# A change to a kernel

A Trainium2 kernel in raw Bass. Each change is traced through the code before it is run; then its result is given, and at the end why.

## The inputs

From the reference program:

~~~python
D_MODEL = 1024
BATCH = 1
SEQ = 256
DEPTH = 2
MEM_TOKENS = 256
HEAD_DIM = 64
ROPE_THETA = 500000.0
PARTIAL_ROT = HEAD_DIM // 4
Q_BLOCK = 128
RMS_EPS = 1e-6
LN_EPS = 1e-5
DSA_HEADS = 8
DSA_TOPK = 256
IDX_HEADS = 4
IDX_DIM = 64
MLA_HEADS = 8
MLA_Q_RANK = 384
MLA_KV_RANK = 256
MLA_NOPE = 64
MLA_ROPE = 32
MLA_V = 64
DIFF_HEADS = 4
DIFF_DIM = 64
SGU_CHUNK = 128
SGU_GROUPS = 8
SGU_WIDTH = 512
MEM_HEADS = 4
MEM_DIM = 128
N_BRANCH = 5
BRANCH_WIDTH = 512
SPLIT_SIZES = (
    DSA_HEADS * HEAD_DIM, HEAD_DIM, HEAD_DIM,
    IDX_HEADS * IDX_DIM, IDX_DIM, IDX_HEADS,
    MLA_Q_RANK, MLA_KV_RANK, MLA_ROPE,
    2 * DIFF_HEADS * DIFF_DIM, 2 * DIFF_HEADS * DIFF_DIM, DIFF_HEADS * 2 * DIFF_DIM,
    SGU_WIDTH, SGU_WIDTH,
    MEM_HEADS * MEM_DIM,
    N_BRANCH * BRANCH_WIDTH,
    N_BRANCH * D_MODEL,
)
IN_WIDTH = sum(SPLIT_SIZES)
DEPTH_2 = 1
D_MIX = D_MODEL
GLA_HEADS = 4
GLA_DV = (D_MIX // 2) // GLA_HEADS
GLA_DK = GLA_DV // 2
GLA_GATE_RANK = 16
def setup_inputs(seed=0):
    out = dict(first_inputs(seed))
    for name, value in second_inputs(seed + 1).items():
        if name != "x":
            out[name + "_2"] = value
    return out
def setup_inputs(seed=0):
    import zlib
    import numpy as np
    out = dict(_drawn_inputs(seed))
    spreads = {}
    factors = {'mla_q_norm_g': 8.0,
     'mla_kv_norm_g': 3.812,
     'diff_norm_g': 6.499,
     'sgu_ln_g': 7.255,
     'sgu_ln_b': 7.552,
     'sgu_b': 5.286,
     'mem_norm_g': 8.0,
     'b_gla_gate_2': 3.174,
     'g_gla_out_2': 3.339}
    for name, (base, spread) in spreads.items():
        noise = np.random.default_rng([zlib.crc32(name.encode()), seed]).standard_normal(out[name].shape)
        drawn = base * np.exp(spread * noise) if base else spread * noise
        out[name] = __import__('jax').numpy.asarray(drawn.astype(out[name].dtype))
    for name, factor in factors.items():
        out[name] = (out[name] * factor).astype(out[name].dtype)
    return out
~~~

## The kernel

This version passes the check below. Parts that the changes do not touch are left out, as marked.

~~~python
from contextlib import ExitStack
import numpy as np
import concourse.bass as bass
from concourse import mybir
F32 = mybir.dt.float32
F32R = mybir.dt.float32r
BF16 = mybir.dt.bfloat16
I32 = mybir.dt.int32
ALU = mybir.AluOpType
ACT = mybir.ActivationFunctionType
AX_X = mybir.AxisListType.X
P = 128
TILES = 2
TOK = P * TILES
BANK = 512
# ... lines 16 to 23 left out
COL = dict(zip(NAMES, np.concatenate([[0], np.cumsum(WIDTHS)[:-1]]).tolist()))
# ... lines 25 to 38 left out
class Steps:
    def __init__(self, eng, sem):
        self.eng, self.sem, self.n = eng, sem, 0
    def did(self, ins):
        self.n += 1
        return ins.then_inc(self.sem, 1)
    def settle(self):
        if self.n:
            self.eng.wait_ge(self.sem, self.n)
def rsqrt(v, st, y, x, t, scale, eps):
    st.settle()
    st.did(v.tensor_scalar(x, x, scale, eps, ALU.mult, ALU.add))
    st.settle()
    st.did(v.tensor_scalar(y.bitcast(I32), x.bitcast(I32), -0.5, MAGIC, ALU.mult, ALU.add))
    for _ in range(3):
        st.settle()
        st.did(v.scalar_tensor_tensor(t, y, -0.5, y, ALU.mult, ALU.mult))
        st.settle()
        st.did(v.tensor_tensor(t, t, x, ALU.mult))
        st.settle()
        st.did(v.scalar_tensor_tensor(y, t, 1.5, y, ALU.add, ALU.mult))
def unit(name, lhs, kc, src, n, pair=None, opens=True, closes=True):
    x = Record()
    x.name, x.lhs, x.kc, x.src, x.n, x.pair, x.opens, x.closes = name, lhs, kc, src, n, pair, opens, closes
    return x
def step(name, kind, after=(), before=None, narrow=False, j=0, kc=0, src=None, dst=None, gain=None, gain_ready=None, shift=None,
         scale=1.0, w=P, rows=P, b="", t=0, g=0, r=0, i=0, n=0, heads=()):
    s = Record()
    s.name, s.kind, s.after, s.before, s.narrow, s.j, s.kc, s.src, s.dst = name, kind, after, before, narrow, j, kc, src, dst
    s.gain, s.gain_ready, s.shift, s.scale, s.w, s.rows, s.b, s.t, s.g = gain, gain_ready, shift, scale, w, rows, b, t, g
# ... lines 69 to 76 left out
        begin, placed, at, load, closed = {}, {"start": 0}, {}, {}, {}
# ... lines 78 to 109 left out
        self.bank, self.seq, count, uses = {}, {}, {}, [0] * AUX
# ... lines 111 to 135 left out
def load_ahead(m, sp, w, free):
    for i in range(RAW_SLOTS):
        free(i)
        sp.dma_start(m.raw[:, i, :].rearrange("p (k n) -> p k n", n=512),
                     w[2 * i * P:2 * (i + 1) * P, 0:512].rearrange("(k p) n -> p k n", p=P)).then_inc(m.ahead_in, 16)
    sp.wait_ge(m.ahead_in, 16 * RAW_SLOTS)
def split_high(m, act, plan, s):
# ... lines 143 to 147 left out
    act.activation(m.wh[:, s.i % SPLIT_SLOTS, 0:w], m.raw[:, s.i % RAW_SLOTS, 0:w], ACT.Copy).then_inc(m.hi_ready, 1)
# ... lines 149 to 199 left out
def turn_blocks(m, pe, k, blocks, ready):
    take_bank(m, pe, k)
    for r in ready:
        pe.wait_ge(*r)
    for i, src in enumerate(blocks):
        last = pe.transpose(m.aux[0:src.shape[-1], k.bank, i * P:(i + 1) * P], src, m.ident[:, :])
    last.then_inc(m.aux_ready, 1)
def split_cols(s, m):
    return 2 * s.j, min(2, s.kc - 2 * s.j)
def split_blocks(s, m):
    k0, kn = split_cols(s, m)
    return [s.src(t)[:, (k0 + i) * P:(k0 + i + 1) * P] for i in range(kn) for t in range(TILES)]
def split_hi(m, act, plan, s):
# ... lines 213 to 216 left out
        last = act.activation(hi[:, k0:k0 + kn, :], m.aux[:, k.bank, 0:kn * TOK].rearrange("p (k n) -> p k n", n=TOK), ACT.Copy)
    else:
        if s.gain_ready:
            act.wait_ge(*s.gain_ready)
        for i in range(kn):
            last = act.activation(hi[:, k0 + i, :], m.aux[:, k.bank, i * TOK:(i + 1) * TOK], ACT.Copy,
                                  scale=s.gain[:, k0 + i:k0 + i + 1])
# ... lines 224 to 229 left out
        last = dve.tensor_tensor(lo[:, k0:k0 + kn, :], m.aux[:, k.bank, 0:kn * TOK].rearrange("p (k n) -> p k n", n=TOK),
                                 hi[:, k0:k0 + kn, :].bitcast(F32), ALU.subtract)
# ... lines 232 to 237 left out
def mean_square(dve, st, stats, out, src, width):
    n = -(-width // BANK)
    w = width // n
    for t in range(TILES):
        for c in range(n):
            st.did(dve.bn_stats(stats[:, t, c, :], src(t)[:, c * w:(c + 1) * w]))
    st.settle()
    for t in range(TILES):
        st.did(dve.bn_aggr(stats[:, t, 2, 0:2], stats[:, t, 0:n, :]))
    st.settle()
    mean = stats[:, :, 2, 0]
    st.did(dve.tensor_tensor(out, mean, mean, ALU.mult))
    st.settle()
    st.did(dve.tensor_tensor(out, out, stats[:, :, 2, 1], ALU.add))
def norm_stats(m, dve, st, col, after=None):
    st.settle()
    for c in range(2):
        st.did(dve.bn_stats(m.stats[:, 0, c, :], m.h[:, 0, c * BANK:(c + 1) * BANK]))
    st.settle()
    st.did(dve.bn_aggr(m.stats[:, 0, 2, 0:2], m.stats[:, 0, 0:2, :]))
    st.settle()
    mean = m.stats[:, 0, 2, 0:1]
    st.did(dve.scalar_tensor_tensor(m.ms[:, col:col + 1], mean, mean, m.stats[:, 0, 2, 1:2], ALU.mult, ALU.add))
    dve.wait_ge(*after)
    rsqrt(dve, st, m.rs[:, col:col + 2], m.ms[:, col:col + 2], m.nt[:, col:col + 2], 1.0, 1e-6)
    st.settle()
def square_tile(m, act, col):
    act.activation(m.mixed[:, 1, :], m.h[:, 1, :], ACT.Square, scale=1.0 / 32, accum_out=m.ms[:, col + 1:col + 2])\
       .then_inc(m.squared, 1)
def setup_block(nc, m, x, mem, positions, mem_norm_g, c, rel_bias, buckets, mem_w_kv):
    def mem_src(t):
        return m.mixed[:, t, :]
    steps = [step(f"mem{j}", "split", j=j, kc=8, src=mem_src, dst="mem", gain=m.gain, gain_ready=(m.small_in, 32)) for j in range(4)]
    plan = Plan([], steps)
    with nc.Block() as block:
        @block.sync
        def _(sp):
            sp.dma_start(m.pos_i[:, :], positions.rearrange("o (t p) -> p (o t)", p=P)).then_inc(m.pos_in, 16)
            sp.dma_start(m.mixed[:, :, :], mem[0].rearrange("(t p) d -> p t d", p=P)).then_inc(m.mem_in, 16)
# ... lines 277 to 285 left out
            sp.wait_ge(m.pos_in, 16)
            sp.wait_ge(m.bias_in, 16)
        @block.gpsimd
        def _(pool):
# ... lines 290 to 308 left out
            pool.wait_ge(m.pos_in, 16)
# ... lines 310 to 317 left out
            for out, quarter in ((m.sin_in, 0.0), (m.cos_in, 0.25)):
                st.did(pool.tensor_scalar(k, a, float(1.0 / (2 * np.pi)), quarter, ALU.mult, ALU.add))
                st.settle()
                st.did(pool.tensor_scalar(k, k, big, None, ALU.add))
# ... lines 322 to 324 left out
                src = a
                for part in TWO_PI_PARTS:
                    st.did(pool.tensor_scalar(m.product[:, :, :], k, -part, None, ALU.mult))
                    st.settle()
                    st.did(pool.tensor_tensor(out[:, :, :], m.product[:, :, :], src, ALU.add))
                    st.settle()
                    src = out[:, :, :]
                if quarter:
                    st.did(pool.tensor_scalar(out[:, :, :], out[:, :, :], float(np.pi / 2), None, ALU.add))
                    st.settle()
                for op, turn in ((ALU.is_gt, -1.0), (ALU.is_lt, 1.0)):
                    st.did(pool.tensor_scalar(k, out[:, :, :], -turn * PI_BELOW, turn * float(np.float32(2 * np.pi)), op, ALU.mult))
                    st.settle()
                    st.did(pool.tensor_tensor(out[:, :, :], out[:, :, :], k, ALU.add))
                    st.settle()
                pool.tensor_scalar(out[:, :, :], out[:, :, :], PI_BELOW, -PI_BELOW, ALU.min, ALU.max).then_inc(m.angles, 1)
        @block.vector
        def _(dve):
            st = Steps(dve, m.dve_step)
# ... lines 344 to 356 stand in the diff
            st.settle()
            st.did(dve.tensor_scalar(m.c_silu[:, :], m.c_tanh, 0.5, None, ALU.mult))
# ... lines 359 to 364 stand in the diff
            act.activation(m.c_tanh, m.c_col, ACT.Tanh, scale=0.5).then_inc(m.gate_tanh, 1)
            act.wait_ge(m.angles, 2)
            n0, n1 = 8, 16
            for (c, s_, lo, n) in ((m.cos_p, m.sin_p, 0, n0), (m.cos_m, m.sin_m, n0, n1)):
                for half in range(2):
                    act.activation(c[:, :, half * n:half * n + n], m.cos_in[:, :, lo:lo + n], ACT.Sin)
                    act.activation(s_[:, :, half * n:half * n + n], m.sin_in[:, :, lo:lo + n], ACT.Sin,
                                   scale=-1.0 if half == 0 else 1.0)
            for _, s in plan.order:
                split_hi(m, act, plan, s)
            act.wait_ge(m.aux_ready, 5)
            act.activation(m.bias_out, m.aux[0:MOBA_HEADS, 0, 0:REL], ACT.Copy).then_inc(m.bias_rows_ready, 1)
        @block.tensor
# ... lines 378 to 384 stand in the diff
            pe.matmul(m.aux[0:MOBA_HEADS, 0, 0:REL], m.rel_bias, m.buckets, start=True, stop=True).then_inc(m.aux_ready, 1)
def layer_units(m, l, w_in, mem_w_kv, mla_w_uq, mla_w_ukv, w_branch, w_out):
    def part(w, col, n):
        return lambda k0, kn: w[k0 * P:(k0 + kn) * P, col:col + n].rearrange("(k p) n -> p k n", p=P)
    def inw(name, col, n):
        return unit(name, "x", 8, part(w_in[l], col, n), n)
    us = [unit("memk", "mem", 8, part(mem_w_kv[l], 0, 512), 512), unit("memv", "mem", 8, part(mem_w_kv[l], 512, 512), 512)]
# ... lines 392 to 426 left out
def layer_steps(m):
    def region(name, n=512):
        return lambda t: m.proj[:, t, COL[name]:COL[name] + n]
    def split(name, kc, src, dst, after, before, gain=None, gain_ready=None):
        return [step(f"{name}{j}", "split", after=after, before=before, j=j, kc=kc, src=src, dst=dst, gain=gain,
                     gain_ready=gain_ready) for j in range(-(-kc // 2))]
    def turn(name, n, src, w, dst, rows, after, scale=1.0):
        return [step(f"{name}{j}", "turn", after=after, j=j, src=src, w=w, dst=dst, rows=rows, scale=scale)
# ... lines 435 to 441 left out
    s += split("x", 8, lambda t: m.mixed[:, t, :], "x", [("norm_x", 3)], "u_sv", m.gain, (m.small_in, 16))
    s += turn("memk", 4, lambda t: m.memk[:, t, :], P, m.k["e"], P, [("memk", 1), ("x3", 0)])
    s += [step(f"sgu_norm{i}", "sgu_norm", after=[("u_sv", i)], i=i) for i in range(3)]
    s += [step(f"sgu_z{t}", "sgu_z", after=[("u_su", 1)], t=t) for t in range(TILES)]
    s += turn("eq", 4, region("eq"), P, m.q["e"], P, [("u_eq", 1)], scale=float(P) ** -0.5)
    s += attention_steps("e", lambda t: [("eq1", 1)], 2)
    s += [step("rope_d", "rope", after=[("u_dk", 0)])]
    s += turn("dq", 4, region("dq"), P, m.q["c"], P, [("u_dk", 3)], scale=0.125)
# ... lines 450 to 453 left out
    s += turn("aq", 4, region("aq"), P, m.q["a"], P, [("u_p1", 3), ("v_e10", 0)], scale=0.125)
# ... lines 455 to 464 left out
    s += turn("bq", 8, lambda t: m.proj[:, t, COL["su"]:COL["su"] + 768], 96, m.q["b"], 96, [("ukv1", 3), ("diff_mix2", 0)], scale=96.0 ** -0.5)
# ... lines 466 to 501 left out
        last = act.activation(m.pexp[:, n % PEXP, i * w:(i + 1) * w], m.aux[:, k.bank, i * w:(i + 1) * w], ACT.Exp,
                              bias=m.neg_max[:, 4 * n + i:4 * n + i + 1], accum_out=m.sums[s.b][:, s.t, h:h + 1])
    last.then_inc(m.aux_done[k.bank], 1)
def keep_probs(m, act, plan, s):
# ... lines 506 to 509 left out
    act.activation(m.pt[:, hs, 0:c, :], m.aux[:, k.bank, :].rearrange("p (h c n) -> p h c n", c=c, n=P),
                   ACT.Copy).then_inc(m.aux_done[k.bank], 1)
# ... lines 512 to 520 left out
def layer_block(nc, m, l, weights, small, w_ada, mem_w_next):
    (norm_g, mla_q_norm_g, mla_kv_norm_g, diff_lambda, diff_norm_g, sgu_ln_g, sgu_ln_b, sgu_w, sgu_b) = small
    plan = Plan(layer_units(m, l, *weights), layer_steps(m), rate=1, ahead=RAW_SLOTS)
# ... lines 524 to 530 left out
    OUT = {"a": "aq", "b": "cq", "c": "dq", "d": "su", "e": "eq"}
    seen = []
# ... lines 533 to 559 left out
    with nc.Block() as block:
        @block.sync
        def _(sp):
            parts = w_ada[0].rearrange("k (l n) -> l k n", l=m.depth)[l]
            for s in plan.slabs:
                load_slab(m, sp, plan, s)
                i = (s.i - 8) // 2
                if s.i % 2 == 0 and 0 <= i < 8 * m.ada_parts:
                    if i:
                        sp.wait_ge(m.ada_used, i)
# ... lines 570 to 574 left out
        def _(pe):
            pe.wait_ge(m.consts, 1)
            for kind, s in plan.order:
                if kind == "slab":
                    multiply(m, pe, plan, s, lhs_ready(s))
                elif kind == "ada_sum":
                    k = plan.bank[s.name]
                    take_bank(m, pe, k)
                    pe.wait_ge(m.ada_used, 8 * s.i + 8)
# ... lines 584 to 591 left out
                elif kind == "turn":
# ... lines 593 to 598 left out
                    turn_blocks(m, pe, plan.bank[s.name], blocks, ready)
                elif kind == "sgu_w":
                    turn_blocks(m, pe, plan.bank[s.name], [m.sgu_raw[:, 4 * s.j + i, :] for i in range(4)], [(m.sgu_in, 16)])
# ... lines 602 to 640 left out
                elif kind == "value":
# ... lines 642 to 647 left out
                    if s.b == "e":
                        pe.wait_ge(*unit_is_done(m, plan, "memv"))
# ... lines 650 to 656 left out
        def _(act):
# ... lines 658 to 670 left out
            for kind, s in plan.order:
                if kind == "slab":
                    if s.i + LEAD < len(plan.slabs):
                        split_high(m, act, plan, plan.slabs[s.i + LEAD])
                    if s.i < len(loads):
                        dst, src, sem_ = loads[s.i]
                        act.dma_start(dst, src).then_inc(sem_, 16)
                elif kind == "norm_x":
                    square_tile(m, act, 0)
                elif kind == "evac":
                    src = m.pairs[s.pair][:, :, 0:s.n]
                    done = m.dense_done[s.pair]
# ... lines 683 to 690 stand in the diff
                            c = 512 * int(s.name[3]) if s.name[:3] == "u_p" else COL[s.name[2:]]
                            dst = m.proj[:, :, c:c + s.n]
                        act.activation(dst, src, ACT.Copy).then_inc(done, 1)
                    elif s.name[:3] == "ukv":
                        act.wait_ge(m.slab_used, plan.last_slab[s.name] + 1)
                        h0 = 4 * int(s.name[3])
                        for t in range(TILES):
                            heads = m.pairs[s.pair][:, t, :].rearrange("p (h d) -> p h d", d=128)
                            kf = m.kfull[:, t, :].rearrange("p (h d) -> p h d", d=96)
                            act.activation(kf[:, h0:h0 + 4, 0:64], heads[:, :, 0:64], ACT.Copy)
                            vv = m.vb[:, t, :].rearrange("p (h d) -> p h d", d=64)
                            last = act.activation(vv[:, h0:h0 + 4, :], heads[:, :, 64:128], ACT.Copy)
                        last.then_inc(done, 1)
                    elif s.name[:5] == "gate_":
                        act.wait_ge(m.slab_used, plan.last_slab[s.name] + 1)
                        act.activation(m.th[:, :, :], src, ACT.Tanh, scale=0.5).then_inc(m.gate_tanh, 1)
                    elif s.name[:5] == "merge":
# ... lines 708 to 711 left out
                        act.activation(m.sg[:, :, :], src, ACT.Tanh, scale=0.5).then_inc(done, 1)
                elif kind == "split":
                    split_hi(m, act, plan, s)
                elif kind == "turn":
# ... lines 716 to 719 left out
                    act.activation(s.dst[:, 2 * s.j:2 * s.j + 2, :],
                                   m.aux[0:s.rows, k.bank, :].rearrange("p (k n) -> p k n", n=TOK), ACT.Copy,
                                   scale=s.scale).then_inc(m.aux_done[k.bank], 1)
# ... lines 723 to 726 left out
                elif kind == "ada_sum":
                    k = plan.bank[s.name]
                    act.wait_ge(m.aux_ready, k.n + 1)
                    act.activation(m.ada[:, bass.ds(l, 1), 4 * s.i:4 * s.i + 4], m.aux[:, k.bank, 0:4].unsqueeze(1), ACT.Copy)\
# ... lines 731 to 737 left out
        def _(pool):
            st = Steps(pool, m.pool_step)
            def rotate(x, heads, half, cos, sin, last_inc):
# ... lines 741 to 750 left out
                ins = pool.tensor_tensor(x, x, r, ALU.add)
# ... lines 752 to 757 left out
            for kind, s in plan.order:
                if kind == "ada":
                    chunk = s.i % 8
                    pool.wait_ge(m.ada_in, 16 * s.i + 16)
                    if chunk == 0:
                        if s.i:
                            pool.wait_ge(m.aux_ready, plan.bank[f"ada_sum{s.i // 8 - 1}"].n + 1)
                        pool.tensor_scalar(m.ada_acc[:, :], m.ada_w[:, :], m.c_silu[:, 0:1], None, ALU.mult).then_inc(m.ada_used, 1)
                    else:
                        st.did(pool.tensor_scalar(m.ada_w[:, :], m.ada_w[:, :], m.c_silu[:, chunk:chunk + 1], None, ALU.mult))
                        st.settle()
                        pool.wait_ge(m.ada_used, s.i)
                        pool.tensor_tensor(m.ada_acc[:, :], m.ada_acc[:, :], m.ada_w[:, :], ALU.add).then_inc(m.ada_used, 1)
                if kind != "rope":
                    continue
# ... lines 773 to 801 left out
        def _(dve):
# ... lines 803 to 820 left out
            def choose(t, part):
# ... lines 822 to 826 left out
                src = work if part else sc
                for _ in range(2):
# ... lines 829 to 832 left out
                    src = work
# ... lines 834 to 842 left out
            for kind, s in plan.order:
# ... lines 844 to 846 left out
                elif kind == "norm_x":
# ... lines 848 to 850 left out
                    last.then_inc(m.normed, 1)
# ... lines 852 to 882 left out
                if kind == "sgu_z":
# ... lines 884 to 887 left out
                    dve.tensor_tensor(z.rearrange("p (g d) -> p g d", d=64), m.aux[:, k.bank, :].rearrange("p (g d) -> p g d", d=64),
                                      m.sgu_bias[:, :].unsqueeze(2).to_broadcast([P, 8, 64]), ALU.add).then_inc(m.aux_done[k.bank], 1)
# ... lines 890 to 912 left out
                elif kind == "value":
# ... lines 914 to 917 left out
                    if s.b != "c":
                        dst = m.proj[:, s.t, COL[OUT[s.b]]:COL[OUT[s.b]] + 512].rearrange("p (h d) -> p h d", d=d)
                        dve.tensor_tensor(dst, bank, inv.unsqueeze(2).to_broadcast([P, n, d]), ALU.mult)\
                           .then_inc(m.aux_done[k.bank], 1)
                    else:
                        dst = m.diff_o[:, s.t, :, :, :][:, s.g, :, :]
# ... lines 924 to 926 left out
                        if s.g == 0 and s.t == 0:
# ... lines 928 to 933 left out
                            dve.tensor_reduce(m.lam[:, 0:2], pr[:, :, 0, :], AX_X, ALU.add).then_inc(m.lam_ready, 1)
# ... lines 935 to 961 left out
                if kind == "gate":
# ... lines 963 to 966 left out
                    dve.scalar_tensor_tensor(m.th[:, :, :], m.th[:, :, :], 1.0, g, ALU.add, ALU.mult).then_inc(m.dense_done[u], 1)
# ... lines 968 to 979 left out
                elif kind == "evac" and s.name[:4] == "out_":
                    i, u = outs.index(s.name), s.pair
                    src = m.pairs[u]
# ... lines 983 to 985 left out
                    dve.scalar_tensor_tensor(m.sg[:, :, :], m.sg[:, :, :], 1.0, src, ALU.add, ALU.mult).then_inc(m.dense_done[u], 1)
# ... lines 987 to 989 left out
                    else:
                        dve.wait_ge(m.mixed_up, i - 1)
                        dve.scalar_tensor_tensor(mx, m.sg[:, :, :], 0.5, mx, ALU.mult, ALU.add).then_inc(m.mixed_up, 1)
                elif kind == "evac" and s.name[:3] == "res":
                    c = 512 * int(s.name[3])
                    dve.wait_ge(m.slab_used, plan.last_slab[s.name] + 1)
                    dve.tensor_tensor(m.h[:, :, c:c + 512], m.h[:, :, c:c + 512], m.pairs[s.pair],
                                      ALU.add).then_inc(m.dense_done[s.pair], 1)
# ... lines 998 to 1020 left out
    def part(w, col, n, row=0):
# ... lines 1022 to 1038 left out
def second_steps(m):
    def split(name, kc, src, dst, after, before, scale=None, shift=None, narrow=False):
        return [step(f"{name}{j}", "shifted" if scale is not None else "split", after=after, before=before, j=j, kc=kc, src=src,
                     dst=dst, gain=scale, shift=shift, gain_ready=None, narrow=narrow) for j in range(-(-kc // 2))]
    def turn(name, n, src, dst, after, scale=1.0):
# ... lines 1044 to 1053 left out
    for n, src, dst in (("qa", m.qa, m.qa_t), ("ka", m.ka, m.ka_t), ("qb", m.qb, m.qb_t)):
# ... lines 1055 to 1067 left out
def second_block(nc, m, weights, small, out):
    (final_norm_g, b_ada, g_mix, w_gla_gate, b_gla_gate, g_gla_out, g_mlp, g_final) = small
    plan = Plan(second_units(*weights), second_steps(m), rate=2)
# ... lines 1071 to 1075 left out
    seen = []
# ... lines 1077 to 1087 left out
    with nc.Block() as block:
        @block.sync
        def _(sp):
            ada = [m.ada_row[i * 1024:(i + 1) * 1024] for i in range(6)]
            sp.dma_start(m.row_pt, final_norm_g.partition_broadcast(P)).then_inc(m.small_in2, 16)
            for dst, src in ((m.ada_bias, b_ada[0]), (m.g_mix, g_mix[0]), (m.g_mlp, g_mlp[0])):
                sp.dma_start(dst, src.rearrange("(k p) -> p k", p=P)).then_inc(m.small_in, 16)
            for s in plan.slabs:
# ... lines 1096 to 1102 left out
                if s.last and s.unit.name == "w_mk":
                    sp.wait_ge(*aux_is_done(m, plan, "ada_rows"))
                    sp.dma_start(m.ada_row.rearrange("(k p) -> k p", p=P), m.ada_t).then_inc(m.gates_out, 16)
                if s.last and s.unit.name == "w_mv":
                    sp.wait_ge(m.gates_out, 16)
                    sp.dma_start(m.gate_a, ada[2].partition_broadcast(P)).then_inc(m.gates_in, 16)
                    sp.dma_start(m.gate_m, ada[5].partition_broadcast(P)).then_inc(m.gates_in, 16)
                if s.last and s.unit.name == "y11":
                    sp.wait_ge(m.aux_ready, plan.bank["v_m10"].n + 1)
                    sp.dma_start(m.row_pt, g_final.partition_broadcast(P)).then_inc(m.sgu_in, 16)
            for sem_, n in ((m.small_in, 48), (m.small_in3, 32), (m.small_in4, 16), (m.bias_in, 16), (m.sgu_in, 16)):
                sp.wait_ge(sem_, n)
            for t in range(TILES):
                sp.wait_ge(m.out_ready, 1 + t)
                sp.dma_start(out[0, t * P:(t + 1) * P, :], m.mixed[:, t, :]).then_inc(m.mem_in, 16)
            sp.wait_ge(m.mem_in, 16 * TILES)
        @block.tensor
        def _(pe):
            pe.wait_ge(m.consts, 1)
            for kind, s in plan.order:
# ... lines 1123 to 1154 left out
                elif kind == "gla_sum":
                    take_bank(m, pe, k)
                    pe.wait_ge(m.gla_log, 5)
                    pe.wait_ge(m.tables, 4)
# ... lines 1159 to 1236 left out
        def _(act):
            square_tile(m, act, 0)
            def norm(n, ready):
                act.wait_ge(*ready)
                square_tile(m, act, 2 * n)
                act.wait_ge(m.normed, n)
                act.activation(m.mixed[:, 1, :], m.h[:, 1, :], ACT.Copy, scale=m.rs[:, 2 * n + 1:2 * n + 2]).then_inc(m.normed_act, 1)
            for kind, s in plan.order:
# ... lines 1245 to 1252 left out
                elif kind == "norm_m":
                    norm(2, (m.h_ready, 2))
                elif kind == "evac" and s.name == "w_gr":
                    act.wait_ge(m.slab_used, plan.last_slab[s.name] + 1)
                    act.activation(m.th[:, :, :], m.pairs[s.pair], ACT.Tanh, scale=0.5).then_inc(m.gate_tanh, 1)
                elif kind == "evac" and s.name[:2] == "w_":
                    act.wait_ge(m.slab_used, plan.last_slab[s.name] + 1)
                    c = COL_2[s.name[2:]]
                    act.activation(m.proj_2[:, :, c:c + s.n], m.pairs[s.pair][:, :, 0:s.n], ACT.Copy).then_inc(m.dense_done[s.pair], 1)
                elif kind == "evac" and s.name[:2] == "up":
                    j = int(s.name[2])
                    act.wait_ge(m.slab_used, plan.last_slab[s.name] + 1)
                    if j:
                        act.wait_ge(m.hidden, 2 * j)
                    act.activation(m.th[:, :, :], m.pairs[2], ACT.Relu).then_inc(m.dense_done[2], 1)
                    act.wait_ge(m.gated, j + 1)
                    act.activation(m.lhs[f"hid{j % 2}"][0], m.hid, ACT.Copy).then_inc(m.hidden, 1)
                elif kind == "split":
                    split_hi(m, act, plan, s)
                elif kind == "shifted":
# ... lines 1273 to 1275 left out
                    for i in range(kn):
                        last = act.activation(m.lhs[s.dst][0][:, k0 + i, :], m.aux[:, k.bank, i * TOK:(i + 1) * TOK], ACT.Identity,
                                              scale=s.gain[:, k0 + i:k0 + i + 1], bias=s.shift[:, k0 + i:k0 + i + 1])
                    last.then_inc(m.shifted_hi, 1)
                elif kind == "turn":
                    act.wait_ge(m.aux_ready, k.n + 1)
                    act.activation(s.dst[:, 2 * s.j:2 * s.j + 2, :], m.aux[:, k.bank, :].rearrange("p (k n) -> p k n", n=TOK), ACT.Copy,
                                   scale=s.scale).then_inc(m.aux_done[k.bank], 1)
                elif kind == "ada_rows":
                    act.wait_ge(m.aux_ready, k.n + 1)
                    act.activation(m.ada_t, m.aux[0:48, k.bank, 0:P], ACT.Copy).then_inc(m.aux_done[k.bank], 1)
                elif kind == "turn_gg":
                    act.wait_ge(m.aux_ready, k.n + 1)
                    act.activation(m.gg_t, m.aux[0:GATE_RANK, k.bank, 0:TOK], ACT.Copy).then_inc(m.aux_done[k.bank], 1)
# ... lines 1290 to 1294 left out
                elif kind == "gla_sum":
                    act.wait_ge(m.aux_ready, k.n + 1)
                    bank = m.aux[:, k.bank, :].rearrange("p (t n) -> p t n", t=TILES)
                    if s.i == 0:
                        act.activation(m.ka, bank, ACT.Exp, scale=-1.0)
# ... lines 1300 to 1303 left out
                elif kind == "inner":
                    act.wait_ge(m.aux_ready, k.n + 1)
                    act.activation(m.inner[:, s.r, :, :], m.aux[:, k.bank, :].rearrange("p (b n) -> p b n", n=P), ACT.Copy)\
# ... lines 1307 to 1311 left out
            act.wait_ge(m.h_ready, 4)
            square_tile(m, act, 6)
        @block.gpsimd
        def _(pool):
# ... lines 1316 to 1329 left out
            st.did(pool.memset(m.chunk_ones[64:P, 1:2], 1.0))
            st.settle()
            st.did(pool.memset(m.from_start[0:64, 64:P], 0.0))
            st.did(pool.memset(m.to_end[64:P, 0:64], 0.0))
            st.settle()
            for q in range(4):
# ... lines 1336 to 1341 stand in the diff
                                          pattern=[[0, 4], [1, P]], channel_multiplier=-1))
            st.settle()
            pool.memset(m.inner[0:64, :, :, 64:P], 0.0).then_inc(m.masked, 1)
        @block.vector
        def _(dve):
            st = Steps(dve, m.dve_step)
            def norm(n):
                norm_stats(m, dve, st, 2 * n, (m.squared, n + 1))
                dve.tensor_scalar(m.mixed[:, 0, :], m.h[:, 0, :], m.rs[:, 2 * n:2 * n + 1], None, ALU.mult).then_inc(m.normed, 1)
            for kind, s in plan.order:
                k = plan.bank.get(s.name) if kind not in ("slab", "evac") else None
                if kind == "slab":
# ... lines 1354 to 1366 stand in the diff
                    for scale, g in ((m.scale_a, m.g_mix), (m.scale_m, m.g_mlp)):
                        last = dve.scalar_tensor_tensor(scale, scale, 1.0, g, ALU.add, ALU.mult)
                    last.then_inc(m.scaled, 1)
                    dve.wait_ge(m.scaled, 1)
                elif kind == "first_lows":
                    for i in range(LEAD):
                        split_low(m, dve, plan.slabs[i])
                elif kind == "norm_m":
                    norm(2)
                elif kind == "split":
                    split_lo(m, dve, plan, s)
                elif kind == "shifted":
                    k0, kn = split_cols(s, m)
                    tmp, (hi, lo) = m.shift_tmp[:, s.j % 2, :, :], m.lhs[s.dst]
# ... lines 1381 to 1387 left out
                    for i in range(kn):
                        last = dve.tensor_scalar(lo[:, k0 + i, :], tmp[:, i, :], s.shift[:, k0 + i:k0 + i + 1], None, ALU.add)
                    last.then_inc(m.aux_done[k.bank], 1)
                elif kind == "gla_z":
                    dve.wait_ge(m.aux_ready, k.n + 1)
                    z, e = m.log_decay, m.th[:, 0, :].rearrange("p (t n) -> p t n", t=TILES)
                    dve.tensor_tensor(z, m.aux[:, k.bank, :].rearrange("p (t n) -> p t n", t=TILES),
                                      m.b_gate.unsqueeze(1).to_broadcast([P, TILES, 256]), ALU.add).then_inc(m.aux_done[k.bank], 1)
# ... lines 1396 to 1398 left out
                    dve.tensor_scalar(e, e, 1.0, None, ALU.add).then_inc(m.gla_log, 1)
# ... lines 1400 to 1402 left out
                    dve.scalar_tensor_tensor(z, e, -1.0 / GLA_TAU, z, ALU.mult, ALU.add).then_inc(m.gla_log, 1)
# ... lines 1404 to 1410 left out
                elif kind == "state":
# ... lines 1412 to 1417 left out
                    for r in range(2):
# ... lines 1419 to 1421 left out
                        else:
                            for p in range(2):
                                d = 2 * (2 * (s.n // 2) + p) + s.n % 2
                                last = dve.scalar_tensor_tensor(m.state[rows(r), s.n, p, :], m.state[rows(r), s.n - 1, p, :],
                                                                m.decay[rows(r), d:d + 1], new[:, p, :], ALU.mult, ALU.add)
                    last.then_inc(m.aux_done[k.bank], 1)
                elif kind == "gla_o":
                    dve.wait_ge(m.aux_ready, k.n + 1)
                    o = m.mixed[:, s.t, 0:512].rearrange("p (b r d) -> p b r d", b=2, r=2)[:, :, s.r, :]
                    dve.tensor_copy(o, m.aux[:, k.bank, 0:256].rearrange("p (b d) -> p b d", b=2)).then_inc(m.aux_done[k.bank], 1)
                elif kind == "gla_norm":
                    u = plan.unit["w_gr"].pair
                    dve.wait_ge(m.gate_tanh, 1)
                    dve.scalar_tensor_tensor(m.th[:, :, :], m.th[:, :, :], 1.0, m.pairs[u], ALU.add, ALU.mult).then_inc(m.dense_done[u], 1)
# ... lines 1436 to 1438 left out
                    o = m.mixed[:, :, 0:512].rearrange("p t (h d) -> p t h d", d=128)
# ... lines 1440 to 1442 left out
                    st.did(dve.tensor_reduce(m.ms[:, 8:16].rearrange("p (t h) -> p t h", t=TILES), sq, AX_X, ALU.add))
                    rsqrt(dve, st, m.rs[:, 8:16], m.ms[:, 8:16], m.nt[:, 8:16], 1.0 / 128, 1e-6)
                    st.settle()
                    r = m.rs[:, 8:16].rearrange("p (t h) -> p t h", t=TILES)
# ... lines 1447 to 1449 left out
                    o = m.mixed[:, :, 0:512]
# ... lines 1451 to 1456 left out
                elif kind == "value":
                    inv = inverse_sums(m, dve, st, plan, att, s)
                    dve.wait_ge(m.aux_ready, k.n + 1)
                    dve.tensor_tensor(m.mixed[:, s.t, 512:1024].rearrange("p (h d) -> p h d", d=64),
                                      m.aux[:, k.bank, :].rearrange("p (h d) -> p h d", d=64),
                                      inv.unsqueeze(2).to_broadcast([P, 8, 64]), ALU.mult).then_inc(m.aux_done[k.bank], 1)
                elif kind == "evac" and s.closes and s.name[:2] in ("y1", "do"):
                    c = 512 * int(s.name[-1])
# ... lines 1465 to 1470 stand in the diff
                    dve.wait_ge(*unit_is_done(m, plan, s.name))
                    st.settle()
                    dve.tensor_tensor(m.h[:, :, c:c + 512], m.h[:, :, c:c + 512], m.th[:, :, :], ALU.add).then_inc(m.h_ready, 1)
                    dve.wait_ge(m.h_ready, (2 if s.name[0] == "d" else 0) + int(s.name[-1]) + 1)
                elif kind == "evac" and s.name[:2] == "up":
# ... lines 1476 to 1478 left out
                    dve.wait_ge(m.hidden, 2 * j + 1)
                    hi, lo = m.lhs[f"hid{j % 2}"]
                    dve.tensor_tensor(lo, m.hid, hi.bitcast(F32), ALU.subtract).then_inc(m.hidden, 1)
            norm_stats(m, dve, st, 6, (m.squared, 4))
            dve.wait_ge(m.sgu_in, 16)
            for t in range(TILES):
                dve.scalar_tensor_tensor(m.mixed[:, t, :], m.h[:, t, :], m.rs[:, 6 + t:7 + t], m.row_pt, ALU.mult, ALU.mult)\
                   .then_inc(m.out_ready, 1)
def allocate(nc, ctx, depth):
    def sb(name, shape, dt=F32):
        return ctx.enter_context(nc.sbuf_tensor("b_" + name, shape, dt))
    def sem(name):
        return ctx.enter_context(nc.semaphore(name))
    m = Record()
    m.depth = depth
    m.raw = sb("raw", [P, RAW_SLOTS, SLAB])
    m.wh = sb("wh", [P, SPLIT_SLOTS, SLAB], F32R)
    m.wl = sb("wl", [P, SPLIT_SLOTS, SLAB], F32R)
    xh, xl = sb("xh", [P, 8, TOK], F32R), sb("xl", [P, 8, TOK], F32R)
    mh, ml = sb("mh", [P, 8, TOK], F32R), sb("ml", [P, 8, TOK], F32R)
    gh, gl = sb("gh", [P, 4, TOK], F32R), sb("gl", [P, 4, TOK], F32R)
# ... lines 1500 to 1502 left out
    m.ada_w, m.ada_acc = sb("ada_w", [P, 512]), sb("ada_acc", [P, 512])
    m.h = sb("h", [P, TILES, 1024])
    m.proj = sb("proj", [P, TILES, PROJ])
    kv = sb("kv", [P, 2560])
    m.memk = kv[:, 0:1024].rearrange("p (t n) -> p t n", t=TILES)
    m.memv = kv[:, 1024:2048].rearrange("p (t n) -> p t n", t=TILES)
    m.kfull = kv[:, 0:1536].rearrange("p (t n) -> p t n", t=TILES)
    m.vb = kv[:, 1536:2560].rearrange("p (t n) -> p t n", t=TILES)
    m.qk_a = sb("qk_a", [P, 8, TOK])
    m.qk_b = sb("qk_b", [P, 16, TOK])
    pt = sb("pt", [P, 8 * 2 * P])
    m.pt = pt[:, :].rearrange("p (h c n) -> p h c n", h=8, c=2)
    m.sgu_raw = pt[:, 0:1024].rearrange("p (g j) -> p g j", g=8)
    m.pexp = sb("pexp", [P, PEXP, BANK])
    m.th = sb("th", [P, TILES, 512])
    m.sgu_g, m.sgu_be = m.th[:, 0, :], m.th[:, 1, :]
    m.sg = sb("sg", [P, TILES, 512])
    m.sgu_t = m.sg[:, :, :].rearrange("p t n -> p (t n)").rearrange("p (g i) -> p g i", i=P)
    m.mixed = sb("mixed", [P, TILES, 1024])
# ... lines 1522 to 1524 left out
    m.unchosen = sb("unchosen", [P, TILES, TOK], BF16)
    m.ident = sb("ident", [P, P])
    m.neg_ident = sb("neg_ident", [P, P], BF16)
    m.later = sb("later", [P, TOK], BF16)
    m.later_neg = sb("later_neg", [P, P])
    m.upto = sb("upto", [P, P])
    m.kk = sb("kk", [P, TILES, 2 * P])
    m.rot = m.proj[:, :, COL["sv"] + 256:COL["sv"] + 512]
    m.diff_g = sb("diff_g", [P, P])
    m.lam_in = sb("lam_in", [P, 256])
    small = sb("small", [P, 441])
    at = [0]
# ... lines 1537 to 1545 left out
    m.stats = cut(36, TILES, 3, 6)
    m.ms, m.rs, m.nt = cut(16), cut(16), cut(16)
    m.sgu_bias, m.wi, m.best = cut(8), cut(8, TILES, 4), cut(8)
    m.sums = {b: cut(16, TILES, 8) for b in "abce"}
    m.sums["m"] = m.sums["a"]
    m.inv = cut(16, TILES, 8)
    m.neg_max = cut(4 * 22)
# ... lines 1553 to 1559 stand in the diff
    m.ada_bias = m.pexp[:, 0, 0:48]
    cols = m.ada[:, :, :].rearrange("p l n -> p (l n)")
    m.shift_a, m.scale_a, m.shift_m, m.scale_m = (cols[:, 8 * i:8 * i + 8] for i in (0, 1, 3, 4))
    m.ada_cols = cols
    m.sin_m = small2[:, 0:64].rearrange("p (t n) -> p t n", t=TILES)
    n = 24
# ... lines 1566 to 1569 left out
    m.pos_i = small2[:, 64:66].bitcast(I32)
    m.dense = ctx.enter_context(nc.psum_tensor("dense", [P, 4, BANK], F32))
    m.aux = ctx.enter_context(nc.psum_tensor("aux", [P, AUX, BANK], F32))
# ... lines 1573 to 1587 left out
    m.row_pt = pt[:, 0:1024]
# ... lines 1589 to 1595 left out
    m.consts = sem("consts")
    m.arrived = [sem(f"arrived{i}") for i in range(RAW_SLOTS)]
    m.dense_done = [sem(f"dense_done{i}") for i in range(3)]
    m.aux_done = [sem(f"aux_done{i}") for i in range(AUX)]
    m.freqs, m.diffed, m.sgu_out, m.hi_ready, m.lo_ready, m.slab_used = (sem(n) for n in ("freqs", "diffed", "sgu_out", "hi_ready", "lo_ready", "slab_used"))
    m.aux_ready, m.turned_hi, m.normed, m.small_in, m.small_in2, m.small_in3 = (sem(n) for n in ("aux_ready", "turned_hi", "normed", "small_in", "small_in2", "small_in3"))
    m.small_in4, m.mem_in, m.sgu_in, m.sgu_normed, m.low_rank, m.roped = (sem(n) for n in ("small_in4", "mem_in", "sgu_in", "sgu_normed", "low_rank", "roped"))
    m.chosen, m.max_ready, m.lam_ready, m.gate_tanh, m.gated, m.mixed_up = (sem(n) for n in ("chosen", "max_ready", "lam_ready", "gate_tanh", "gated", "mixed_up"))
# ... lines 1604 to 1610 stand in the diff
    with ExitStack() as ctx:
        ctx.enter_context(nc.allow_non_contiguous_dma(reason="gains and biases by feature, a few KB"))
        m = allocate(nc, ctx, depth)
        m.q, m.k = {}, {}
        m.lam_inits = [0.8 - 0.6 * float(np.exp(-0.3 * l)) for l in range(depth)]
        setup_block(nc, m, *[ins[n] for n in ("x", "mem", "positions", "mem_norm_g", "c_2", "rel_bias_2", "buckets", "mem_w_kv")])
# ... lines 1617 to 1642 left out
~~~

## The check

Each version is built for the chip and then run in the instruction-level simulator with its race detector on. The run must end, and the outputs must be finite and agree with the reference within bounds. A version can fail by a data race, a semaphore race, a deadlock, NaN or inf, wrong values, a read of memory that it has not written, or a refusal by the build. The simulator fills memory that was never written with NaN and refuses most reads of bytes that still belong to an earlier tile.

## Change 1, to the kernel above

~~~diff
--- before.py
+++ after.py
@@ -344,13 +344,6 @@
             for l, v in enumerate(m.lam_inits):
                 st.did(dve.memset(m.lam_init[:, l:l + 1], v))
                 st.did(dve.memset(m.one_less_lam[:, l:l + 1], 1.0 - v))
-            dve.wait_ge(m.mem_in, 16)
-            mean_square(dve, st, m.stats, m.ms[:, 0:2], mem_src, 1024)
-            rsqrt(dve, st, m.rs[:, 0:2], m.ms[:, 0:2], m.nt[:, 0:2], 1.0, 1e-6)
-            st.settle()
-            for t in range(TILES):
-                last = dve.tensor_scalar(m.mixed[:, t, :], m.mixed[:, t, :], m.rs[:, t:t + 1], None, ALU.mult)
-            last.then_inc(m.normed, 1)
             dve.memset(m.rel_bias[REL_BUCKETS:REL_BUCKETS + 1, :], 1.0).then_inc(m.ones_ready, 1)
             dve.wait_ge(m.gate_tanh, 1)
             st.did(dve.scalar_tensor_tensor(m.c_tanh, m.c_tanh, 1.0, m.c_col, ALU.add, ALU.mult))
@@ -359,6 +352,8 @@
             st.did(dve.memset(m.ones_col[:, :], 1.0))
             for _, s in plan.order:
                 split_lo(m, dve, plan, s)
+            mean_square(dve, st, m.stats, m.ms[:, 0:2], mem_src, 1024)
+            rsqrt(dve, st, m.mem_rs[:, :], m.ms[:, 0:2], m.nt[:, 0:2], 1.0, 1e-6)
         @block.scalar
         def _(act):
             act.wait_ge(m.small_in2, 16)
@@ -378,7 +373,7 @@
         def _(pe):
             pe.wait_ge(m.consts, 1)
             for _, s in plan.order:
-                turn_blocks(m, pe, plan.bank[s.name], split_blocks(s, m), [(m.normed, 1)])
+                turn_blocks(m, pe, plan.bank[s.name], split_blocks(s, m), [(m.mem_in, 16)])
             pe.wait_ge(*aux_is_done(m, plan, "mem0"))
             pe.wait_ge(m.small_in4, 32)
             pe.wait_ge(m.ones_ready, 1)
@@ -683,8 +678,12 @@
                     if s.name[:3] in ("mem", "u_s", "u_e", "u_d", "u_p", "uq0", "uq1"):
                         act.wait_ge(m.slab_used, plan.last_slab[s.name] + 1)
                         if s.name in ("memk", "memv"):
-                            dst = {"memk": m.memk, "memv": m.memv}[s.name][:, :, :]
-                        elif s.name[:2] == "uq":
+                            for t in range(TILES):
+                                last = act.activation({"memk": m.memk, "memv": m.memv}[s.name][:, t, :], src[:, t, :], ACT.Copy,
+                                                      scale=m.mem_rs[:, t:t + 1])
+                            last.then_inc(done, 1)
+                            continue
+                        if s.name[:2] == "uq":
                             c = COL["su"] + 512 * int(s.name[2])
                             dst = m.proj[:, :, c:c + s.n]
                         else:
@@ -1336,6 +1335,10 @@
                 r = slice(32 * q, 32 * q + 32)
                 pool.tensor_scalar(m.from_middle[r, :], (m.from_start if q % 2 else m.to_end)[r, :], 1.0 if q % 2 else -1.0,
                                    None, ALU.mult).then_inc(m.tables, 1)
+            pool.wait_ge(m.normed, 1)
+            pool.wait_ge(m.normed_act, 1)
+            for t in range(TILES):
+                pool.tensor_scalar(m.h[:, t, :], m.h[:, t, :], m.rs[:, t:t + 1], None, ALU.mult).then_inc(m.x_ready, 1)
             for r in range(2):
                 pool.wait_ge(*aux_is_done(m, plan, f"inner{r}"))
                 st.did(pool.affine_select(out=m.inner[:, r, :, :], in_=m.inner[:, r, :, :], compare_op=ALU.is_ge, fill=0.0, base=0,
@@ -1354,13 +1357,34 @@
                     if s.i + LEAD < len(plan.slabs):
                         split_low(m, dve, plan.slabs[s.i + LEAD])
                 elif kind == "norm_in":
-                    norm_stats(m, dve, st, 0, (m.squared, 1))
+                    def squares(col):
+                        for c in range(2):
+                            st.did(dve.bn_stats(m.stats[:, 0, c, :], m.h[:, 0, c * BANK:(c + 1) * BANK]))
+                        st.settle()
+                        st.did(dve.bn_aggr(m.stats[:, 0, 2, 0:2], m.stats[:, 0, 0:2, :]))
+                        st.settle()
+                        mean = m.stats[:, 0, 2, 0:1]
+                        st.did(dve.scalar_tensor_tensor(m.ms[:, col:col + 1], mean, mean, m.stats[:, 0, 2, 1:2], ALU.mult, ALU.add))
+                    squares(0)
+                    dve.wait_ge(m.squared, 1)
                     dve.wait_ge(m.small_in2, 16)
                     for t in (1, 0):
-                        dve.scalar_tensor_tensor(m.h[:, t, :], m.h[:, t, :], m.rs[:, t:t + 1], m.row_pt, ALU.mult, ALU.mult)\
-                           .then_inc(m.scales, 1)
+                        dve.tensor_tensor(m.h[:, t, :], m.h[:, t, :], m.row_pt, ALU.mult).then_inc(m.scales, 1)
+                    st.settle()
+                    st.did(dve.tensor_scalar(m.ms[:, 0:2], m.ms[:, 0:2], 1e-6, None, ALU.add))
                     dve.wait_ge(m.scales, 2)
-                    norm(1)
+                    squares(2)
+                    st.did(dve.reciprocal(m.nt[:, 2:4], m.ms[:, 0:2]))
+                    dve.wait_ge(m.squared, 2)
+                    st.settle()
+                    st.did(dve.tensor_tensor(m.ms[:, 2:4], m.ms[:, 2:4], m.nt[:, 2:4], ALU.mult))
+                    st.settle()
+                    st.did(dve.tensor_scalar(m.ms[:, 2:4], m.ms[:, 2:4], 1e-6, None, ALU.add))
+                    rsqrt(dve, st, m.rs[:, 0:4], m.ms[:, 0:4], m.nt[:, 0:4], 1.0, 0.0)
+                    st.settle()
+                    st.did(dve.tensor_tensor(m.rs[:, 2:4], m.rs[:, 0:2], m.rs[:, 2:4], ALU.mult))
+                    st.settle()
+                    dve.tensor_scalar(m.mixed[:, 0, :], m.h[:, 0, :], m.rs[:, 2:3], None, ALU.mult).then_inc(m.normed, 1)
                     dve.wait_ge(m.small_in, 48)
                     dve.tensor_tensor(m.ada_cols, m.ada_cols, m.ada_bias, ALU.add).then_inc(m.ada_in, 1)
                     dve.wait_ge(m.ada_in, 1)
@@ -1465,6 +1489,7 @@
                     gate = (m.gate_a if s.name[0] == "y" else m.gate_m)[:, c:c + 512]
                     dve.wait_ge(m.slab_used, plan.last_slab[s.name] + 1)
                     dve.wait_ge(m.gates_in, 32)
+                    dve.wait_ge(m.x_ready, TILES)
                     st.settle()
                     dve.tensor_tensor(m.th[:, :, :], m.pairs[s.pair], gate.unsqueeze(1).to_broadcast([P, TILES, 512]), ALU.mult)\
                        .then_inc(m.dense_done[s.pair], 1)
@@ -1553,7 +1578,8 @@
     m.lam, m.lam_init, m.one_less_lam = cut(8), cut(depth), cut(depth)
     m.pos = cut(2)
     m.cos_p, m.sin_p, m.cos_m, m.sin_m = cut(32, TILES, 16), cut(32, TILES, 16), cut(64, TILES, 32)[:, :, :], None
-    small2 = sb("small2", [P, 66])
+    small2 = sb("small2", [P, 68])
+    m.mem_rs = small2[:, 66:68]
     m.ada_parts = ADA_PARTS // depth
     m.ada = sb("ada", [P, depth, 4 * m.ada_parts])
     m.c_silu, m.ones_col = cut(8), cut(1)
@@ -1604,7 +1630,7 @@
     m.dve_step, m.act_step, m.pool_step, m.gla_log, m.gla_scaled, m.gla_normed = (sem(n) for n in ("dve_step", "act_step", "pool_step", "gla_log", "gla_scaled", "gla_normed"))
     m.tables, m.masked, m.scaled, m.shifted_hi, m.bias_in, m.bias_rows_ready = (sem(n) for n in ("tables", "masked", "scaled", "shifted_hi", "bias_in", "bias_rows_ready"))
     m.ones_ready, m.ada_in, m.angles = (sem(n) for n in ("ones_ready", "ada_in", "angles"))
-    m.squared, m.scales, m.out_ready, m.normed_act, m.h_ready, m.pos_in, m.ahead_in, m.hidden, m.gates_out, m.gates_in, m.ada_used = (sem(n) for n in ("squared", "scales", "out_ready", "normed_act", "h_ready", "pos_in", "ahead_in", "hidden", "gates_out", "gates_in", "ada_used"))
+    m.squared, m.scales, m.out_ready, m.normed_act, m.h_ready, m.pos_in, m.ahead_in, m.hidden, m.x_ready, m.gates_out, m.gates_in, m.ada_used = (sem(n) for n in ("squared", "scales", "out_ready", "normed_act", "h_ready", "pos_in", "ahead_in", "hidden", "x_ready", "gates_out", "gates_in", "ada_used"))
     m.cleared = range(m.arrived[0].num, m.ada_used.num + 1)
     return m
 def network(nc, depth, ins, out):
~~~

### Trace

1. Hunks in order.
- H1: removes the setup DVE block: the wait `(m.mem_in, 16)`, `mean_square`, `rsqrt` into `m.rs`, the in-place scaling of `m.mixed`, the increment of `m.normed`.
- H2: adds `mean_square` and `rsqrt` into `m.mem_rs` after the `split_lo` loop; touches `m.stats`, `m.ms[:,0:2]`, `m.nt[:,0:2]`, `dve_step`.
- H3: setup transposes wait on `(m.mem_in, 16)` instead of `(m.normed, 1)`.
- H4: the `memk`/`memv` evacuation becomes two activations, one per tile, with scale `m.mem_rs[:, t:t+1]`.
- H5: second-block Pool waits on `normed` and `normed_act`, scales `m.h` by `m.rs[:, t]`, increments `x_ready`.
- H6: `norm_in` rewritten; touches `m.stats`, `m.ms[:,0:4]`, `m.nt[:,0:4]`, `m.rs[:,0:4]`, `m.h`, `m.mixed[:,0]`, `squared`, `scales`, `normed`.
- H7: DVE waits `(m.x_ready, 2)` in the `y1`/`do` evacuation.
- H8: `small2` grows from 66 to 68 columns; `m.mem_rs` is 66:68.
- H9: semaphore `x_ready` added.

2. H1, H3: the waits that leave. DVE loses `wait_ge(m.mem_in, 16)` and setup loses one `normed` increment, whose printed consumer was the PE wait replaced in H3. `mem_in` has one printed DMA in setup, so 16 means `m.mixed` has landed and PE reads written data.
Does the moved `mean_square` read `m.mixed` unordered? It follows four `split_lo` steps that read `m.aux` banks filled by those transposes. The waits of `split_lo` (lines 224 to 229) are left out. Its printed line reads `m.aux[:, k.bank]` and `hi`, both downstream of PE's `mem_in` wait. Nothing in setup writes `m.mixed` after the DMA now, so PE and DVE both only read it.

3. H2: `mem_rs`. `rsqrt` first updates `x` in place, then writes `y.bitcast(I32)`, then three Newton rounds, each behind `st.settle()`. Columns 66:68 lie past `pos_i` (64:66) and `sin_m` (0:64). The writer is in setup and the reader in `layer_block`; the code between blocks (lines 1617 to 1642) is left out. The final instruction carries a `dve_step` increment with no printed settle after it, so this boundary stays open and undecided.

4. H4: arithmetic and counts. The evacuated pair has tokens on partitions, [128, 2, 512], and the RMS factor is one per token. Scaling rows after the matmul equals scaling before it; the per-feature `gain` remains in `split_hi`. The scale is an fp32 [128,1] SBUF operand on ScalarE with a PSUM input, which is legal. `done` still rises by 1, on the last activation, and the Trainium skill, "PSUM — Partial Sum Buffer", gives ScalarE's queue as strict FIFO. `continue` skips only the shared activation.

5. H6, start: `squares(0)`. The old `norm_stats` opened with `st.settle()`; `squares` does not. On entry to `norm_in` the stats were last used in an earlier block unless a left-out step precedes it. Counting `dve_step` from a base b: `bn_stats` b+1, b+2; settle; `bn_aggr` b+3; settle to b+3; the `scalar_tensor_tensor` that reads `m.stats[:,0,2,0:2]` and writes `ms[0]` is b+4.
The two multiplies of `m.h` follow the settle at b+2, which covers the `bn_stats` reads of `h[:,0]`, and `wait_ge(m.squared, 1)`, which covers ScalarE's Square of `h[:,1]`. `row_pt` is covered by `small_in2` at 16.

6. The add and `squares(2)`. `st.settle()` waits for b+4, so the stats read and `ms[0]` write are complete; `ms[1]` is covered by `squared` 1. The add
`st.did(dve.tensor_scalar(m.ms[:, 0:2], m.ms[:, 0:2], 1e-6, None, ALU.add))` is b+5.
`wait_ge(m.scales, 2)` covers the `h` writes, not b+5. In `squares(2)`: `bn_stats` b+6, b+7 overwrite stats last read at b+3, already settled. The settle to b+7 also covers b+5. `bn_aggr` is b+8, settle, then the write of `ms[2]` is b+9.

7. The reciprocal. `dve.reciprocal(m.nt[:, 2:4], m.ms[:, 0:2])` is b+10, issued right after b+9 with no wait. Does it depend on b+9? It reads `ms[0:2]`, written at b+5 and settled; it writes `nt[2:4]`. Instruction b+9 reads stats and writes `ms[2:3]`. The columns are disjoint, so the pair needs no order.
Then `wait_ge(m.squared, 2)` and a settle to b+10 precede the multiply of `ms[2:4]` by `nt[2:4]`. The add of 1e-6 has its own settle, and `rsqrt` opens with one. After it, a settle precedes `rs[2:4] = rs[0:2] * rs[2:4]` (in place on the same elements), and another precedes its use as a pointer scalar. The Trainium skill, "VectorE: DVE Perf Modes", warns that a statistic used by the next DVE op without a semaphore is read stale; each such pair here has its settle.

8. ScalarE's side. `norm(n, ready)` waits `ready`, squares `h[:,1]` into `ms[3]` for n = 1, waits `normed` 1, and writes `mixed[:,1] = h[:,1] * rs[3]`. The call site (lines 1245 to 1252) is left out, so `ready` is unseen. `scales` still reaches 1 after tile 1 and 2 after tile 0, in the same order (1, 0) as before. `ms[3]` is disjoint from DVE's `ms[0:3]` writes until the `squared` 2 wait. `normed` 1 fires after the `rs[2:4]` product is settled, which orders the `rs[3]` read.

9. Values. With a = ms1 + eps and h' = h·g, the old stream was h'·a^(-1/2), whose mean square is ms(h')/a. The new code forms ms(h')·(1/a) + eps, takes its inverse root, and multiplies by a^(-1/2). So `mixed` = h'·a^(-1/2)·r2, the same quantity. Both tiles use scale 1: `square_tile` uses (x/32)², a sum over 1024. `rsqrt` with eps 0.0 gets positive inputs. It overwrites `nt[0:4]` only after the reciprocal was consumed.

10. H5: Pool's in-place scaling of `m.h`. Readers before it: DVE's last multiply (`normed` 1) and ScalarE's copy (`normed_act` 1); both are waited on. `rs[0:2]` is final before `normed` 1, and later printed `norm_stats` calls write columns 4:6 and 6:8, and `gla_norm` 8:16. Operands are SBUF fp32, legal on GpSimd; the two tiles are disjoint.
Can `normed` 2 meet the wait ambiguously? `norm(2)` follows the `y1` evacuations, which wait `x_ready` 2 on the same engine, so increment 2 comes after Pool's wait. `normed_act` 2 needs `normed` 2.

11. Deadlock. Pool now blocks after its four `tables` increments and before the `inner` masks. `norm_in` on DVE waits for `squared`, `small_in2` and `scales`, none given by Pool after that point. `gla_sum`'s `(m.tables, 4)` is supplied before the block. If a step ordered ahead of `norm_in` needed `masked`, it would depend on projections of `mixed`, which follow `norm_in`. No cycle forms.

12. H7: later readers of `h`. The add into `m.h[:, :, c:c+512]` follows `wait_ge(m.x_ready, 2)`, the final count. ScalarE's `norm(2, (m.h_ready, 2))` reads `h` behind those adds.

13. H8, H9. SBUF grows by 8 bytes per partition. `x_ready` is created between `arrived[0]` and `ada_used`, inside `m.cleared`.

14. Weighing. No printed line shows a certain fault. Open items rest on left-out lines: the `split_lo` waits (step 2), the block boundary for `mem_rs` (step 3), and the `ready` argument (step 8). The riskiest new access is Pool's in-place write of `m.h`, closed on the front by `pool.wait_ge(m.normed, 1)` and `pool.wait_ge(m.normed_act, 1)`, and behind by `dve.wait_ge(m.x_ready, TILES)`. The version is expected to pass.

Verdict before the run: it passes the check (chance of passing: 73 in 100).

### Result

The version failed with a data race.

~~~text
RaceCondition: Serialization hazard (Pool instruction with Q7 core 0 reading SBUF partitions 32-47 then Pool instruction with Q7 core 2 reading SBUF partitions 32-47): the earlier instruction is Pool instruction #316 and engine Pool is only synchronized with Pool instructions through #314 when the current instruction issues; two Q7 cores both reading, or both writing, the same 16 SBUF partitions at the same time can corrupt data and hang the Pool engine (seen on trn2 hardware). Make the Pool engine wait for the earlier instruction's completion before it issues the current one.
Earlier instruction:
I-8825 :  PL TensorScalarPtr out=[dt.float32@b_diff_g_set+4096:[[128, 32], [1, 128]]] in=[dt.float32@b_upto_set+4096:[[128, 32], [1, 128]], 1] op0=AluOpType.mult reverse0=False op1=AluOpType.bypass reverse1=False apply_transpose=False is_tensor_scalar_addr=False is_scalar_tensor_tensor=False is_tensor_tensor_scan=False negate_second_output=False  update:S[tables]++1
Current instruction:
I-8830 :  PL TensorScalarPtr wait:S[normed_act]>=1 out=[dt.float32@b_h_set:[[2048, 128], [1, 1024]]] in=[dt.float32@b_h_set:[[2048, 128], [1, 1024]], dt.float32@b_small_set+65:[[441, 128], [1, 1]]] op0=AluOpType.mult reverse0=False op1=AluOpType.bypass reverse1=False apply_transpose=False is_tensor_scalar_addr=False is_scalar_tensor_tensor=False is_tensor_tensor_scan=False negate_second_output=False  update:S[x_ready]++1
~~~

## Trying a fix

The message pairs Pool's q = 1 product, `m.from_middle[r, :]`, with the new scaling of `m.h[:, 0, :]`. Q7 cores count from the operand's start partition. Offset 4096 over rows of 128 is partition 32, so core 0 reads 32-47 in #316; the scaling starts at partition 0, so core 2 reads 32-47. The settle before the q loop explains #314, and q = 0 is likely #315. `normed` and `normed_act` order DVE and ScalarE, not these products. H5 inserted the scaling ahead of the `inner` waits, which likely ordered the products through PE's `(m.tables, 4)`. A repair must make Pool wait for the products at q = 1, 2 and 3. One wait for all four `tables` increments before the scaling covers them; the loop's products are disjoint among themselves.

~~~diff
--- before.py
+++ after.py
@@ -1338,4 +1338,5 @@
             pool.wait_ge(m.normed, 1)
             pool.wait_ge(m.normed_act, 1)
+            pool.wait_ge(m.tables, 4)
             for t in range(TILES):
                 pool.tensor_scalar(m.h[:, t, :], m.h[:, t, :], m.rs[:, t:t + 1], None, ALU.mult).then_inc(m.x_ready, 1)
~~~

All four products complete before either scaling of `m.h` issues, so no core pair can share partitions. Pool waits only for its own earlier increments, so no deadlock cycle is added; the count of 4 matches the printed loop and PE's wait. Both scalings and the masks start at partition 0. The remaining risk is a later fault that this stop hid, such as a bound on values; the printed ordering of `h` and `rs` looks sound. Chance of passing: 88 in 100.

The patched version passed the check.

The run confirms that one wait on `tables` removes the reported race and that the simulator raises nothing further; the patched version was not run on a chip. It cures the fault: Pool's products complete before the scalings issue. It gives up their overlap with the scalings, including that of q = 0, which shares partitions only core for core. Putting the wait ahead of `normed` would serve equally. What ordered the products before the change remains a guess at left-out lines, marked as likely.

## Why change 1 failed

The rule that decides the case is that order of issue on Pool's queue is not order between its Q7 cores. The Trainium skill, "GPSIMD Engine Reference", says consecutive Pool instructions are no barrier between cores. The message adds that two cores must not both read, or both write, the same 16 partitions at the same time; the two instructions that it names read different tensors. Before the change the next Pool instruction stood behind `aux_is_done(m, plan, f"inner{r}")`, likely downstream of PE's wait on `tables`.

The message reports corruption and hangs seen on trn2.

The trace in hindsight. Step 10 went wrong. It checked cross-engine readers of `m.h` and closed that check with "Operands are SBUF fp32, legal on GpSimd; the two tiles are disjoint". It never looked at the preceding Pool instructions. Step 11 saw that "Pool now blocks after its four `tables` increments" but asked only about deadlock.

The diff's own context shows the increments of `tables`, not `pool_step`, and no Pool wait on them. Step 14 picked the right instruction but named only cross-engine lines as closing it. Its "No printed line shows a certain fault" was false, since those printed lines hold the fault, and its list of open items left it out. The open items of steps 2, 3 and 8 stand unchanged in the patched version, and the simulator raised none of them. The counts in steps 5 to 7 recount correctly.

To carry over. When a Pool instruction is added, count the cores of each operand from its start partition. Where a different core may still be at work on the same 16 partitions for an earlier Pool instruction, both reading or both writing, check that Pool waits for that instruction's completion, even if the tensors differ. A wait on another engine's semaphore counts only if it lies downstream of that completion.
